# Forward pass of a hybrid transformer with attention, PEER and feed-forward layers

A Trainium2 kernel in Tile, and a series of changes to it. Each change is traced through the code, then its result is given.

The kernel runs eight stages in sequence on an activation `x` that stays in SBUF, while `Stream` brings the weights in as 128-row chunks of up to 1024 columns. Each chunk is loaded into one of three `wraw` slots, rounded by ScalarE into a `whi` slot, and its remainder is put by VectorE into a `wlo` slot; a product is three matmuls over these halves. PSUM has four `w` slots for short results and four `acc` slots for long sums. Attention heads and expert queries are generators in `self.live`, which `self.step()` advances one `yield` at a time between weight chunks. Tile orders tile accesses and hands out slots, but tiles cut from a `Region` are slices of one larger tile and rotate by a counter alone.

## The inputs

The reference program's inputs, by name, type and shape:

~~~text
x: float32 [1, 256, 1024]
c: float32 [1, 1024]
positions: int32 [1, 256]
mod_w: float32 [2, 1024, 6144]
mod_b: float32 [2, 6144]
norm_g: float32 [2, 2, 1024]
gla_w_in: float32 [1, 1024, 3088]
gla_w_g2: float32 [1, 16, 512]
gla_b_g2: float32 [1, 512]
gla_norm_g: float32 [1, 256]
gla_w_out: float32 [1, 1024, 1024]
kv_mod_w: float32 [1024, 2048]
kv_mod_b: float32 [2048]
kv_norm_g: float32 [1024]
kv_w: float32 [1024, 512]
swa_w_q: float32 [1, 1024, 1024]
swa_sinks: float32 [1, 16]
swa_w_out: float32 [1, 1024, 1024]
peer_w_q: float32 [2, 1024, 2048]
peer_subkeys: float32 [2, 2, 128, 128]
peer_u: float32 [2, 16384, 1024]
peer_v: float32 [2, 16384, 1024]
final_norm_g: float32 [1024]
c_2: float32 [1, 1024]
positions_2: int32 [1, 256]
mod_w_2: float32 [2, 1024, 6144]
mod_b_2: float32 [2, 6144]
norm_g_2: float32 [2, 4, 1024]
ffn_w1_2: float32 [2, 1024, 4096]
ffn_w2_2: float32 [2, 4096, 1024]
a_w_in_2: float32 [1, 1024, 3080]
a_b_gates_2: float32 [1, 8]
a_head_norm_2: float32 [1, 4, 256]
a_w_out_2: float32 [1, 1024, 1024]
b_w_qa_2: float32 [1, 1024, 384]
b_q_norm_2: float32 [1, 384]
b_w_qb_2: float32 [1, 384, 1536]
b_w_o_2: float32 [1, 1024, 1024]
kv_mod_w_2: float32 [1024, 2048]
kv_mod_b_2: float32 [2048]
kv_norm_2: float32 [1024]
w_dkv_2: float32 [1024, 320]
kv_lora_norm_2: float32 [256]
w_ukv_2: float32 [256, 2048]
~~~

## The kernel

This version passes the check below. Parts that the changes do not touch are left out, as marked.

~~~python
from collections import deque
from contextlib import ExitStack
import numpy as np
import concourse.bass as bass
import concourse.tile as tile
from concourse import act_sets, mybir
from concourse._compat import with_exitstack
F32 = mybir.dt.float32
F32R = mybir.dt.float32r
I32 = mybir.dt.int32
U32 = mybir.dt.uint32
AF = mybir.ActivationFunctionType
ALU = mybir.AluOpType
X = mybir.AxisListType.X
PSUM = bass.MemoryType.PSUM
TABLES = {n: i for i, n in enumerate(act_sets.set_names())}
T = 256
D = 1024
KD = D // 128
EPS = 1e-6
NEG = -1.0e30
GROUP, LEAD = 4, 4
COLS = {}
# ... lines 24 to 33 left out
NCOL = COLS["_n"]
CONST = {"_n": 0}
# ... lines 36 to 43 left out
def _constants():
# ... lines 45 to 48 left out
    out["iota"] = np.tile(f, (128, 1))
# ... lines 50 to 74 left out
def _inv_freqs():
# ... lines 76 to 85 left out
    return c1, c2
def _om(w):
    k, n = w.shape
    w = w.reshape(k // 128, 128, n // 128, 128)
    return [w[:, :, j].transpose(1, 0, 2).reshape(128, k) for j in range(n // 128)]
def _kom(w):
    k, n = w.shape
    b = w.reshape(k // 128, 128, n // 128, 128).transpose(1, 0, 2, 3).reshape(128, -1)
    return [b[:, i:i + 1024] for i in range(0, b.shape[1], 1024)]
def _km(w):
    return [w[k:k + 128] for k in range(0, w.shape[0], 128)]
def _pad(w, n):
    return np.concatenate([w, np.zeros((w.shape[0], n - w.shape[1]), w.dtype)], 1)
def _weight_chunks(a):
    c = []
    def zipped(*lists):
        return [x for group in zip(*lists) for x in group]
    w = a["gla_w_in"][0]
    c += zipped(_km(w[:, 2048:3072]), _km(w[:, 1024:2048]))
    c += _om(_pad(w[:, 3072:3088], 128))
    c += zipped(_om(w[:, 512:1024]), _om(w[:, :512]))
    c += _km(a["gla_w_out"][0])
    def peer(l):
        q = a["peer_w_q"][l]
        r = _kom(q[:, :384]) + _kom(q[:, 384:896]) + _om(q[:, 896:])
        u = a["peer_u"][l].reshape(128, 128, 8, 128)
        v = a["peer_v"][l].reshape(128, 128, 1024)
        r += [u[:, j].transpose(2, 1, 0).reshape(128, 1024) for j in range(128)]
        r += [v[:, j] for j in range(128)]
        return r
    c += peer(0)
    kv = a["kv_w"]
    c += _kom(kv)
    heads = []
    for j in range(8):
        lo = 8 * (j // 4) + j % 4
        heads += [lo, lo + 4]
    wq = a["swa_w_q"][0].reshape(D, 16, 64)[:, heads].reshape(D, D)
    wo = a["swa_w_out"][0].reshape(16, 64, D)[heads].reshape(D, D)
    c += _kom(wq[:, :256]) + _om(wq[:, 256:])
    c += _km(wo)
    c += peer(1)
    def ffn(l):
        w1 = a["ffn_w1_2"][l]
        r = _kom(w1[:, :128 * GROUP])
        w1 = _om(w1)
        w2 = _km(a["ffn_w2_2"][l])
        r += w1[GROUP:LEAD]
        for j in range(32):
            r += w1[j + LEAD:j + LEAD + 1] + [w2[j]]
        return r
    w = a["a_w_in_2"][0]
    kq = [x for h in range(0, 512, 128) for x in (w[:, 512 + h:640 + h], w[:, h:h + 128])]
    c += _kom(np.concatenate([np.repeat(w[:, 3072:3080], 32, axis=1)] + kq[:2], 1))
    c += _km(w[:, 1024:2048])
    c += [x for m in kq[2:] for x in _om(m)]
# ... lines 142 to 171 left out
WIDTHS = _widths()
MOD_ORDER = []
def _mods(base, parts):
    for q in parts:
        MOD_ORDER.extend(range(base + 8 * q, base + 8 * q + 8))
# ... lines 177 to 197 left out
    def col(v):
        return np.asarray(v).reshape(-1, 128).T
# ... lines 200 to 214 left out
class Stream:
    RAW, HI, LO = 3, 3, 3
# ... lines 217 to 223 left out
    def load(self, upto):
        while self.nd < min(upto, len(WIDTHS)):
            i, w = self.nd, WIDTHS[self.nd]
            t = self.k.wpool.tile([128, 1024], F32, name="wraw", bufs=self.RAW)
# ... lines 228 to 231 left out
    def high(self, upto):
        while self.nh < min(upto, len(WIDTHS)):
            i, w = self.nh, WIDTHS[self.nh]
            t = self.k.wpool.tile([128, 1024], F32R, name="whi", bufs=self.HI)
            self.nc.scalar.copy(t[:, :w], self.raw[i][:, :w])
            self.hi[i] = t
            self.nh += 1
    def low(self, upto):
        while self.nl < min(upto, len(WIDTHS)):
            i, w = self.nl, WIDTHS[self.nl]
            t = self.k.wpool.tile([128, 1024], F32R, name="wlo", bufs=self.LO)
            self.nc.vector.tensor_sub(t[:, :w], self.raw.pop(i)[:, :w], self.hi[i][:, :w].bitcast(F32))
            self.lo[i] = t
            self.nl += 1
    def prepare(self, ahead=0):
        i = self.at + ahead
        self.high(i + self.HI)
        self.low(i + self.LO)
        self.load(i + self.LO + self.RAW)
    def next(self, budget=1400, prepare=True):
        i = self.at
        if prepare:
            self.prepare()
            self.k.pump(budget)
        self.at += 1
        return self.hi.pop(i), self.lo.pop(i)
# ... lines 258 to 260 left out
    def tile(self, shape, dtype, name=None, tag=None, bufs=1):
        n = int(np.prod(shape[1:]))
        key = tag or name
        if key not in self.tags:
            self.tags[key] = ([self.cut(n) for _ in range(bufs)], [0])
        tiles, at = self.tags[key]
        at[0] += 1
        t = tiles[at[0] % bufs]
        return t if dtype == F32 else t.bitcast(dtype)
# ... lines 270 to 273 left out
class Stats:
# ... lines 275 to 278 left out
    def add(self, src, scale=1.0):
        q = self.pool.tile([128, T], F32, name="sq", tag="sq" + self.tag, bufs=6)
        self.k.nc.scalar.activation(q, src, AF.Square, scale=scale)
        self.squares.append((self.seen, q))
        self.seen += 1
# ... lines 284 to 305 left out
    def close(self):
        self.total()
        return self.rstd()
    def rstd(self):
        nc, k = self.k.nc, self.k
        r = k.keep.tile([128, T], F32, name="r", tag="r") if self.dst is None else self.dst
# ... lines 312 to 314 left out
class Fold:
    def __init__(self, k, pool, a, b, squares=None, name="xa", second=None, prep=()):
        self.k, self.a, self.second, self.prep = k, a, second, prep
        nc = k.nc
        self.x = [pool.tile([128, KD, T + 2], F32R, name=name + n, tag=name + n) for n in "hl"]
# ... lines 320 to 329 left out
    def tile(self, d):
        nc, k = self.k.nc, self.k
        hi, lo = (t[:, d, :T] for t in self.x)
        a = self.a[:, d:d + 1]
        nc.scalar.activation(hi, k.x[:, d], AF.Copy, scale=a)
        for i, st in enumerate(self.stats):
            st.add(k.x[:, d], self.second[:, d:d + 1] if i else 1.0)
        self.end()
        self.late = lambda: nc.vector.scalar_tensor_tensor(lo, k.x[:, d], a, hi.bitcast(F32), op0=ALU.mult,
                                                           op1=ALU.subtract)
        if d % 2:
            for st in self.stats:
                st.pairs(2)
        k.prepare(self.prep, d)
    def end(self):
        if self.late is not None:
            self.late()
        self.late = None
    def close(self):
        nc, k = self.k.nc, self.k
        if self.second is None:
            k.r = self.stats[0].close()
            return k.r
        st = self.stats[1]
        st.total()
        r = k.late.tile([128, T], F32, name="r2")
        nc.scalar.activation(r, st.ss, AF.Ln, scale=1.0 / D, bias=k.eps2)
        nc.scalar.activation(r, r, AF.Exp, scale=-0.5)
        return r
class Kernel:
# ... lines 360 to 397 left out
    def col(self, name, i=0, n=1):
        o = COLS[name][0] + i
        return self.cols[:, o:o + n]
    def const(self, name, pool):
        o, n = CONST[name]
        t = pool.tile([128, n], F32, name="c_" + name)
        self.nc.sync.dma_start(t, self.ins["const"][:, o:o + n])
        return t
    def pw(self, shape):
        return self.psum.tile(shape, F32, name="w", tag="w", bufs=4)
    def pacc(self):
        return [self.psum.tile([128, 512], F32, name="acc", tag="acc", bufs=4) for _ in range(4)]
# ... lines 410 to 412 left out
    def mm3(self, out, l, r, start, stop):
# ... lines 414 to 417 left out
        mm(out, ll, rh, start=False, stop=stop, skip_group_check=True)
    def linear(self, out, x, chunk, n=KD, at=0):
        wh, wl = chunk
        for k in range(n):
            s = slice((at + k) * 128, (at + k + 1) * 128)
            self.mm3(out, (wh[:, s], wl[:, s]), (x[0][:, k], x[1][:, k]), k == 0, k == n - 1)
    def linears(self, outs, x, each=lambda: None):
        n = len(outs)
        for c in range(n):
            wh, wl = self.w.next()
            for k in range(8 * c // n, (8 * c + 7) // n + 1):
                js = [j for j in range(n) if 8 * c <= k * n + j < 8 * c + 8]
                for ws, xs in ((wh, x[0]), (wl, x[0]), (wh, x[1])):
                    for j in js:
                        i = k * n + j - 8 * c
                        self.nc.tensor.matmul(outs[j], ws[:, i * 128:(i + 1) * 128], xs[:, k],
                                              start=k == 0 and ws is wh and xs is x[0],
                                              stop=k == KD - 1 and xs is x[1], skip_group_check=True)
            each()
    def first_linears(self, outs, f):
        r = []
        left = [len(outs)]
        def each():
            left[0] -= 1
            if left[0] == 1:
                self.w.prepare()
                r.append(f.close())
        self.linears(outs, f.x, each)
        return r[0]
    def accumulate(self, acc, chunk, x, first, last, each=lambda d: None):
        wh, wl = chunk
        for d in range(8):
            s = slice(d * 128, (d + 1) * 128)
            self.mm3(self.part(acc, d), (wh[:, s], wl[:, s]), x, first and d % 2 == 0, last)
            if d % 2:
                each(d - 1)
                each(d)
    def tokens(self, acc, x, chunk, k, first, last):
        wh, wl = chunk
        for b in range(2):
# ... lines 458 to 463 left out
    def mods(self, lo, hi, pool, bufs, ahead=2, each=False, c=None):
        tiles = {}
        def load(n):
            if n < hi:
                tiles[n] = pool.tile([128, D], F32, name="mraw", tag="mraw", bufs=bufs)
# ... lines 469 to 489 left out
    def load_c(self, name, pool):
        self.cact = pool.tile([128, D], F32, name="cact", tag="cact")
# ... lines 492 to 495 left out
    def act_c(self):
        self.nc.scalar.activation(self.cact, self.cact, AF.Silu)
        self.tables("natural_log_exp_and_others")
    def tables(self, name):
        nc = self.nc
        nc.scalar.add_instruction(mybir.InstLoadActFuncSet(name=nc.get_next_instruction_name(),
                                                           act_func_set_id=TABLES[name]))
    def rstd(self, pool, srcs, dim, between):
        st = Stats(self, pool, dim, len(srcs))
        for s in srcs:
            st.add(s)
        between()
        return st.close()
    def gain(self, pool, sc, g, name):
        a = pool.tile([128, 8], F32, name=name, tag=name)
        self.nc.vector.scalar_tensor_tensor(a, self.modc[:, sc:sc + 8], 1.0, g, op0=ALU.add,
                                            op1=ALU.mult)
        return a
    def pair(self, pool, n, name, bufs=1):
        return (pool.tile([128, n, T], F32R, name=name + "h", tag=name + "h", bufs=bufs),
                pool.tile([128, n, T], F32R, name=name + "l", tag=name + "l", bufs=bufs))
    def prepare(self, plan, d):
        w = self.w
        for ahead, dh, dl in plan:
            if d == dh:
                w.high(w.at + ahead + w.HI)
            if d == dl:
                w.prepare(ahead)
    def normed(self, pool, srcs, r, a, b, name, after=lambda d: None, prep=((0, 3, 3),)):
        nc = self.nc
        h = self.pair(pool, len(srcs), name) if isinstance(name, str) else name
        late = None
        for d, s in enumerate(srcs):
            late = self.normed_tile(pool, s, r, a[:, d:d + 1], None if b is None else b[:, d:d + 1], h, d, late)
            after(d)
            self.prepare(prep, d)
        late()
        return h
    def gained(self, h, srcs, g):
        nc = self.nc
        for d in range(srcs.shape[1]):
            nc.scalar.activation(h[0][:, d], srcs[:, d], AF.Copy, scale=g[:, d:d + 1])
            nc.vector.scalar_tensor_tensor(h[1][:, d], srcs[:, d], g[:, d:d + 1], h[0][:, d].bitcast(F32),
                                           op0=ALU.mult, op1=ALU.subtract)
    def columns(self, pool, r, name):
        p = self.pw([128, 2, 128])
        for b in range(2):
            self.nc.tensor.transpose(p[:, b], r[:, b * 128:(b + 1) * 128], self.ident)
        c = pool.tile([128, 2], F32, name=name)
        self.nc.vector.tensor_copy(c, p[:, :, 0])
        return c
    def normed_tile(self, pool, s, r, a, b, h, d, between=None):
        nc = self.nc
        t = pool.tile([128, T], F32, name="nt", tag="nt", bufs=3)
# ... lines 550 to 562 left out
        return low
    def xs(self):
        return [self.x[:, d] for d in range(KD)]
    def split(self, pool, src, shape, name, bufs=2):
        h = pool.tile(shape, F32R, name=name + "h", tag=name + "h", bufs=bufs)
        l = pool.tile(shape, F32R, name=name + "l", tag=name + "l", bufs=bufs)
# ... lines 569 to 574 left out
    def add_gated(self, acc, x, g, a, b, second=None, prep=()):
        self.folds = ExitStack()
        F = self.folds.enter_context(self.tc.tile_pool(name=f"fold{g}", bufs=1, side="right", reuse_waits="tile"))
        f = Fold(self, F, a, b, F, second=second, prep=prep)
        chunk = self.w.next(prepare=False)
        self.w.prepare(-1)
        f.shift()
        def each(d):
            self.nc.vector.scalar_tensor_tensor(self.x[:, d], self.part(acc, d), self.modc[:, g + d:g + d + 1],
                                                self.x[:, d], op0=ALU.mult, op1=ALU.add)
            f.tile(d)
        self.accumulate(acc, chunk, x, False, True, each)
        f.end()
        self.f = f
    def add_sandwich(self, pool, acc, x, g, gn):
        nc = self.nc
        gg = self.late.tile([128, 8], F32, name="gg", tag="gg")
        nc.vector.tensor_mul(gg, self.modc[:, g:g + 8], gn)
        y = self.late.tile([128, KD, T], F32, name="y", tag="y")
        chunk = self.w.next(prepare=False)
        self.w.prepare(-1)
        st = Stats(self, pool, D, KD, self.late.tile([128, T], F32, name="ry", tag="ry"))
        def each(d):
            st.add(self.part(acc, d))
            if d % 2:
                st.pairs(2)
        self.accumulate(acc, chunk, x, False, True, each)
        st.total()
        def evacuate(*ds):
            for d in ds:
                nc.scalar.activation(y[:, d], self.part(acc, d), AF.Copy, scale=gg[:, d:d + 1])
        self.w.high(self.w.at + self.w.HI)
        evacuate(0, 1)
        for d in (2, 3, 4):
            nc.vector.tensor_scalar(y[:, d], self.part(acc, d), gg[:, d:d + 1], None, op0=ALU.mult)
        self.w.prepare()
        self.sandwich = y, st.rstd(), evacuate
    def refresh(self, s, between=lambda: None):
        y, r, _ = self.sandwich
        n = s.stop - s.start
# ... lines 615 to 617 left out
    def fold(self, pool, a, b, prep=()):
        f = Fold(self, pool, a, b, pool, prep=prep)
        evacuate = self.sandwich[2]
        for s in (slice(0, 1), slice(1, 2), slice(2, 4), slice(4, 6), slice(6, 8)):
# ... lines 622 to 626 left out
            for d in range(s.start, s.stop):
                f.tile(d)
# ... lines 629 to 632 left out
    def folded(self, pool, p, r, dst, func=AF.Identity, bias=None, scale=1.0):
        nc = self.nc
        t = pool.tile([128, T], F32, name="ft", tag="ft", bufs=2)
        c = pool.tile([128, 1], F32, name="fc", tag="fc", bufs=2)
        nc.vector.tensor_mul(t, p[:, :T], r)
        if bias is None:
            nc.vector.tensor_scalar(c, p[:, T:T + 1], scale, None, op0=ALU.mult)
        else:
            nc.vector.tensor_add(c, p[:, T:T + 1], bias)
        nc.scalar.activation(dst, t, func, bias=c, scale=scale)
# ... lines 643 to 673 left out
    def rotate(self, pool, ps, rot, cos, sin, outs, xs=None):
        nc = self.nc
        if xs is None:
            xs = pool.tile([128, T], F32, name="rx", tag="rx", bufs=3)
# ... lines 678 to 681 left out
        t = pool.tile([128, T], F32, name="rt", tag="rt", bufs=2)
# ... lines 683 to 687 left out
    def run(self):
        nc, tc, ctx = self.nc, self.tc, self.ctx
        self.wpool = ctx.enter_context(tc.tile_pool(name="wpool", bufs=1))
        self.keep = ctx.enter_context(tc.tile_pool(name="keep", bufs=1))
        self.psum = ctx.enter_context(tc.tile_pool(name="psum", bufs=1, space=PSUM))
        ctx.enter_context(tc.manual_schedule())
        self.w = Stream(self, self.ins["weights"])
        self.x = self.keep.tile([128, KD, T], F32, name="x")
        for d in range(0, KD, 4):
            nc.sync.dma_start(self.x[:, d:d + 4], self.ins["x"][:, d:d + 4])
        self.cols = self.keep.tile([128, NCOL], F32, name="cols")
        nc.sync.dma_start(self.cols, self.ins["cols"])
        self.modc = self.keep.tile([128, 224], F32, name="modc")
        self.ones = self.keep.tile([128, 128], F32, name="ones")
        nc.vector.memset(self.ones, 1.0)
        self.eps = self.keep.tile([128, 1], F32, name="eps")
        nc.vector.memset(self.eps, EPS)
        self.eps2 = self.keep.tile([128, 1], F32, name="eps2")
        nc.vector.memset(self.eps2, EPS * EPS)
        self.one = self.ones[:, 0:1]
        stages = (
            ("gla", self.gla), ("peer0", lambda: self.peer(0)), ("swa", self.swa),
            ("peer1", lambda: self.peer(1)),
            ("mlstm", self.mlstm), ("ffn0", lambda: self.ffn(0)),
            ("mla", self.mla), ("ffn1", lambda: self.ffn(1)),
        )
        for name, fn in stages:
# ... lines 715 to 720 left out
    def step(self):
        for g in list(self.live):
            try:
                next(g)
            except StopIteration:
                self.live.remove(g)
    def head_norm(self, P, o, scale, ss):
        junk = P.tile([128, 256], F32, name="junk", tag="junk", bufs=2)
# ... lines 729 to 765 left out
    def gla(self):
        with self.tc.tile_pool(name="gla", bufs=1, reuse_waits="tile") as P:
            self._gla(P)
    def _gla(self, P):
        nc, w = self.nc, self.w
        H = 4
        v = P.tile([128, 2, D], F32, name="v")
        gs = P.tile([128, 2, D], F32, name="gs")
# ... lines 774 to 780 left out
        ga = P.tile([128, 8], F32, name="ga")
        for k in range(KD):
# ... lines 783 to 804 left out
            if k == 0:
# ... lines 806 to 808 left out
                wg2 = P.tile([128, 512], F32, name="wg2")
                nc.gpsimd.memset(wg2, 0.0)
                nc.sync.dma_start(wg2[:16], self.ins["w_g2"])
                reset = P.tile([128, H, 4, 64], F32, name="reset")
                nc.gpsimd.memset(reset, 1.0)
                nc.gpsimd.memset(reset[:, :, :, 0:1], 0.0)
                sc = P.tile([128, H, 2, 128], F32, name="sc")
                nc.gpsimd.memset(sc, 0.0)
                kd = P.tile([128, H, 2, 2, 128], F32, name="kd")
                nc.gpsimd.memset(kd, 0.0)
                qz = P.tile([128, H, 2, 2, 128], F32, name="qz")
# ... lines 820 to 822 left out
        gl = P.tile([128, T], F32, name="gl")
        ks = P.tile([128, H, T], F32, name="ks")
        qs = P.tile([128, H, T], F32, name="qs")
        E1 = P.tile([128, H, T], F32, name="E1")
        E2 = P.tile([128, H, T], F32, name="E2")
        E3 = P.tile([128, H, T], F32, name="E3")
        b = P.tile([128, H, 4, 64], F32, name="b")
        dec = P.tile([128, H, 4], F32, name="dec")
        S = P.tile([128, H, 3, 256], F32, name="S")
        o = P.tile([128, H, 2, 256], F32, name="o")
        ss = P.tile([128, H, 2], F32, name="ss")
        rr = P.tile([128, H, 2], F32, name="rr")
# ... lines 835 to 838 left out
        nb = P.tile([128, 4], F32, name="nb")
# ... lines 840 to 930 left out
    def peer(self, l):
        nc, tc, w = self.nc, self.tc, self.w
        base = 48 * l
        with tc.tile_pool(name=f"peer{l}", bufs=1, reuse_waits="tile") as Q, ExitStack() as first:
            AG = [None, Q.tile([128, 128 - self.NA, T], F32, name="AG")]
            with tc.tile_pool(name=f"peeru{l}", bufs=1, reuse_waits="tile") as P:
                self._peer_u(P, AG, l, base, first)
            with tc.tile_pool(name=f"peerv{l}", bufs=1, reuse_waits="tile") as P:
                mods = self.mods(*((40, 112) if l == 0 else (112, 186)), P, 3, c=("c1", "c2")[l])
                acc = self.pacc()
                wp, ahead = {}, 0
                for j in range(127):
                    if j == 2:
                        self.start_mods(mods, 0.62)
                    while ahead < min(128, j + 2):
                        wp[ahead] = self.split(P, self.ag(AG, ahead), [128, T], "W", 3)
                        ahead += 1
                    if j == self.NA + 14:
                        first.close()
                        self.late = self.later.enter_context(tc.tile_pool(name=f"late{l}", bufs=1, side="right",
                                                                          reuse_waits="tile"))
                        self.rotary = [self.late.tile([128, T], F32, name=n) for n in ("cos", "sin")]
                        if l == 1:
                            root = P.tile([128, KD], F32, name="root")
                            nc.scalar.activation(root, self.col("final_g", 0, 8), AF.Square)
                            nc.scalar.activation(root, root, AF.Ln, bias=self.eps)
                            nc.scalar.activation(root, root, AF.Exp, scale=0.5)
                        if l == 0:
                            scratch = [AG[1][:, i] for i in range(3)]
                            scratch[0] = scratch[0].bitcast(I32)
                            self.bg.append(self.rope("inv1", *self.rotary, scratch))
                    self.accumulate(acc, w.next(), wp.pop(j), j == 0, False)
                self.finish_mods()
                self.tables("natural_log_exp_and_others")
                if l == 0:
                    a = self.gain(P, 104, self.col("kv_norm_g", 0, 8), "na")
                    self.add_gated(acc, wp.pop(127), base + 40, a, self.modc[:, 96:104], prep=((0, 4, 4),))
                else:
                    a = self.gain(P, 120, self.col("norm_g2", 0, 8), "na")
                    nc.vector.tensor_mul(a, a, self.col("final_g", 0, 8))
                    self.add_gated(acc, wp.pop(127), base + 40, a, self.modc[:, 112:120],
                                   root, prep=((0,3,4),))
    NA = 26
    def ag(self, AG, j):
        return AG[0][:, j] if j < self.NA else AG[1][:, j - self.NA]
    def _peer_u(self, P, AG, l, base, front):
        nc, w, tc = self.nc, self.w, self.tc
        R = Region(AG[1][:, 0:8].rearrange("p a t -> p (a t)"))
        a = self.gain(P, base + 32, self.col("norm_g", 16 * l + 8, 8), "pa")
        h = self.pair(P, KD, "h")
        tail = AG[1][:, 90 - self.NA:].rearrange("p a t -> p (a t)")
        S = tail[:, 0:4096].rearrange("p (b h s n) -> p b h s n", b=2, h=8, s=2)
        Z = Region(tail[:, 4096:])
        t4 = lambda n, name, dt=F32: Z.tile([128, n], dt, name)
        bhsk = lambda t: t.rearrange("p (b h s k) -> p b h s k", b=2, h=8, s=2)
        sk = t4(256, "sk").rearrange("p (s n) -> p s n", s=2)
        nc.sync.dma_start(sk, self.ins["subkeys"][l])
        V, I, If = bhsk(t4(512, "V")), bhsk(t4(512, "I", U32)), bhsk(t4(512, "If"))
        C = t4(256, "C").rearrange("p (b h k) -> p b h k", b=2, h=8)
        CI = t4(256, "CI", U32).rearrange("p (b h k) -> p b h k", b=2, h=8)
        CJ = t4(64, "CJ", U32).rearrange("p (s b k) -> p s b k", s=2, b=2)
        PA = t4(64, "PA").rearrange("p (s b k) -> p s b k", s=2, b=2)
        IS = t4(512, "IS").rearrange("p (b s h k) -> p b s h k", b=2, s=2, h=8)
# ... lines 994 to 996 left out
        gT = P.tile([128, 2, T], F32, name="gT")
        iT = P.tile([128, 2, T], F32, name="iT")
# ... lines 999 to 1068 left out
        def place():
            iota4 = self.iota[:, None, :].to_broadcast([128, 4, 128])
            made = {}
            for n in range(T // 4 + 2):
# ... lines 1073 to 1088 left out
                if n < T // 4:
                    o1 = P.tile([128, 4, 128], F32, name="o1", tag="o1", bufs=2)
                    o2 = P.tile([128, 4, 128], F32, name="o2", tag="o2", bufs=2)
# ... lines 1092 to 1107 left out
        def query(i, p, r=None):
            q = Z.tile([128, T], F32, "q", bufs=4)
            if r is None:
                nc.scalar.copy(q, p)
            else:
                self.folded(R, p, r, q)
            yield
            ps = self.pw([128, 2, 128])
            for b in range(2):
                nc.tensor.matmul(ps[:, b], q[:, b * 128:(b + 1) * 128], sk[:, i % 2], start=True, stop=True)
            nc.scalar.copy(S[:, :, i // 2, i % 2], ps)
            if i % 2:
                self.bg.append(topk_head(i // 2))
                if i == 15:
                    self.bg.append(TK)
            yield
        TK, PL = topk_end(), place()
# ... lines 1125 to 1128 left out
        AG[0] = front.enter_context(tc.tile_pool(name=f"first{l}", bufs=1, side="right", reuse_waits="tile")
                                    ).tile([128, self.NA, T], F32, name="AGf")
        def first(d):
            if 0 <= d < 0 + 3:
                self.live.append(query(d - 0, outs[d - 0], r))
                next(self.live[-1])
        self.normed(R, self.xs(), r, a, self.modc[:, base + 24:base + 32], h, first, ((0,1,3),(1,4,6)))
        outs = [b[:, :T] for b in acc]
        self.linears(outs, h)
        for i, p in enumerate(outs):
            self.live.append(query(3 + i, p))
        self.step()
        for i in range(7, 16):
            p = self.pw([128, T])
            if i == 9:
                self.tables("gelu_and_others")
            self.linear(p, h, w.next(1800))
            self.live.append(query(i, p))
            self.step()
        def evac(j, p):
            n = done["tokens"]
            if n < T:
                nc.scalar.activation(self.ag(AG, j)[:, n:], p[:, n:], AF.Gelu)
            if n:
                ge = P.tile([128, T], F32, name="ge", tag="ge", bufs=2)
                nc.scalar.activation(ge[:, :n], p[:, :n], AF.Gelu)
                ag = self.ag(AG, j)
                nc.vector.tensor_mul(ag[:, :n], ag[:, :n], ge[:, :n])
            done["tiles"] = j + 1
        prev = None
        for j in range(128):
            if j == 90:
                self.finish(TK)
            if TK not in self.bg and not self.live and PL is not None:
                if next(PL, None) is None:
                    PL = None
            ch = w.next()
            p = self.pw([128, T])
            self.linear(p, h, ch)
            self.step()
            if prev is not None:
                evac(*prev)
# ... lines 1171 to 1174 left out
    def swa(self):
        with self.tc.tile_pool(name="swa", bufs=1, reuse_waits="tile") as P:
            self._swa(P)
    def _swa(self, P):
# ... lines 1179 to 1181 left out
        kz = P.tile([128, 4, T], F32, name="kz")
        nc.gpsimd.memset(kz, 0.0)
        vz = P.tile([128, 4, 2, 128], F32, name="vz")
        nc.gpsimd.memset(vz, 0.0)
        a2 = self.gain(P, 56, self.col("norm_g", 16, 8), "qa")
        f = self.f
        outs = [self.pw([128, T + 2]) for _ in range(3)]
        outs.append(self.psum.tile([128, 512], F32, name="acc", tag="acc", bufs=4)[:, :T + 2])
        r = self.first_linears(outs, f)
        h = self.normed(P, self.xs(), r, a2, self.modc[:, 48:56], "h")
        self.folds.close()
        cos, sin = self.rotary
        ks = P.tile([128, 2, T], F32, name="ks")
        vs = P.tile([128, 2, T], F32, name="vs")
        def keys(i):
            self.folded(P, outs[i], r, ks[:, i])
            yield
            yield from self.rotate(P, None, rot, cos, sin, [(slice(0, 64), kz[:, 2 * i]),
                                                            (slice(64, 128), kz[:, 2 * i + 1])], ks[:, i])
        def values(i):
# ... lines 1202 to 1209 left out
            yield
        self.live += [keys(0), keys(1), values(0), values(1)]
        oT = self.pair(P, 8, "oT")
        def attend(j, p):
            q = P.tile([128, T], F32, name="q", tag="q", bufs=4)
            yield from self.rotate(P, p, rot, cos, sin, [(slice(0, 128), q)])
            sm = P.tile([128, 2, 384], F32, name="sm", tag="sm", bufs=4)
            st = P.tile([128, 2, 12], F32, name="st", tag="st", bufs=4)
            kv = 2 * (j // 4)
            heads = (8 * (j // 4) + j % 4, 8 * (j // 4) + j % 4 + 4)
            for e in range(2):
                ps = self.pw([128, 384])
                nc.tensor.matmul(ps[:, 0:128], q[:, 0:128], kz[:, kv + e, 0:128], start=True, stop=True)
                nc.tensor.matmul(ps[:, 128:384], q[:, 128:256], kz[:, kv + e], start=True, stop=True)
                nc.vector.scalar_tensor_tensor(sm[:, e], ps, 0.125, mask, op0=ALU.mult, op1=ALU.add)
            yield from self.softmax(P, sm, st, [self.col("sinks", hd) for hd in heads])
            pT = yield from self.transposed(P, sm)
            po = self.pw([128, T])
            for e in range(2):
                nc.tensor.matmul(po[:, :128], vz[:, kv + e, 0], pT[e][:, 0], start=e == 0, stop=e == 1)
            for e in range(2):
                nc.tensor.matmul(po[:, 128:], vz[:, kv + e, 0], pT[e][:, 1], start=e == 0, stop=False)
                nc.tensor.matmul(po[:, 128:], vz[:, kv + e, 1], pT[e][:, 2], start=False, stop=e == 1)
            nc.scalar.copy(oT[0][:, j], po)
            nc.vector.tensor_sub(oT[1][:, j], po, oT[0][:, j].bitcast(F32))
            yield
        outs2 = [self.psum.tile([128, T], F32, name="acc", tag="acc", bufs=4) for _ in range(2)]
        self.linears(outs2, h, self.step)
        self.live += [attend(j, p) for j, p in enumerate(outs2)]
        self.step()
        acc = self.pacc()
        for n in range(2, 15):
            if n < 8:
                p = self.pw([128, T])
                self.linear(p, h, w.next())
                self.live.append(attend(n, p))
            else:
                i = n - 8
                self.accumulate(acc, w.next(), (oT[0][:, i], oT[1][:, i]), i == 0, False)
            self.step()
        assert not self.live
        self.add_gated(acc, (oT[0][:, 7], oT[1][:, 7]), 48 + 16,
                       self.gain(P, 80, self.col("norm_g", 24, 8), "ua"), self.modc[:, 72:80], prep=())
    def softmax(self, P, sm, st, sinks):
        nc = self.nc
        rm = st[:, :, 0:3]
        parts = [(e, b, (slice(0, 128), slice(128, 384))[b]) for e in range(2) for b in range(2)]
        nc.vector.tensor_reduce(rm, sm.rearrange("p e (m k) -> p e m k", m=3), axis=X, op=ALU.max)
        nc.vector.tensor_tensor(rm[:, :, 1:2], rm[:, :, 1:2], rm[:, :, 2:3], op=ALU.max)
        if sinks is not None:
            for e in range(2):
                nc.vector.tensor_scalar(rm[:, e, 0:2], rm[:, e, 0:2], sinks[e], None, op0=ALU.max)
            for e in range(2):
                nc.vector.tensor_scalar(st[:, e, 8:10], rm[:, e, 0:2], sinks[e], -1.0, op0=ALU.subtract,
                                        op1=ALU.mult)
        nc.vector.tensor_scalar(st[:, :, 4:6], rm[:, :, 0:2], -1.0, None, op0=ALU.mult)
        yield
        for e, b, s in parts:
            nc.scalar.activation(sm[:, e, s], sm[:, e, s], AF.Exp, bias=st[:, e, 4 + b:5 + b],
                                 accum_out=st[:, e, 6 + b:7 + b])
        if sinks is not None:
            nc.scalar.activation(st[:, :, 8:10], st[:, :, 8:10], AF.Exp)
            nc.vector.tensor_add(st[:, :, 6:8], st[:, :, 6:8], st[:, :, 8:10])
        nc.vector.reciprocal(st[:, :, 10:12], st[:, :, 6:8])
        yield
        for e, b, s in parts:
            nc.scalar.activation(sm[:, e, s], sm[:, e, s], AF.Copy, scale=st[:, e, 10 + b:11 + b])
        yield
    def transposed(self, P, sm):
        nc, out = self.nc, []
        for e in range(2):
            pt = self.pw([128, 3, 128])
            for m in range(3):
                nc.tensor.transpose(pt[:, m], sm[:, e, m * 128:(m + 1) * 128], self.ident)
            t = P.tile([128, 3, 128], F32, name="pT", tag="pT", bufs=4)
            nc.scalar.copy(t, pt)
            out.append(t)
        yield
        return out
# ... lines 1289 to 1293 left out
    def mlstm(self):
        with self.tc.tile_pool(name="mlstm", bufs=1, reuse_waits="tile") as P, ExitStack() as later:
            self._mlstm(P, later)
    def _mlstm(self, P, later):
        nc, w = self.nc, self.w
        H = 4
        cmask = self.const("cmask", P)
        sel = self.const("sel", P)
        reset = P.tile([128, 4, 64], F32, name="reset")
        nc.gpsimd.memset(reset, 1.0)
        nc.gpsimd.memset(reset[:, :, 0:1], 0.0)
        low = P.tile([128, 4, 64], F32, name="low")
        nc.gpsimd.memset(low, 0.0)
        nc.gpsimd.memset(low[:, :, 0:1], -3.0e38)
        kd = P.tile([128, H, 2, 2, 128], F32, name="kd")
        nc.gpsimd.memset(kd, 0.0)
        qz = P.tile([128, H, 2, 2, 128], F32, name="qz")
        nc.gpsimd.memset(qz, 0.0)
        v = P.tile([128, 2, H, 258], F32, name="v")
        nc.gpsimd.memset(v[:, :, :, 256:258], 1.0)
        mp = P.tile([128, 5], F32, name="mp")
        nc.gpsimd.memset(mp, 0.0)
        ip = P.tile([128, 4, 64], F32, name="ip")
        fp = P.tile([128, 4, 64], F32, name="fp")
        flat = lambda t: t.rearrange("p c s -> p (c s)")
        ks = P.tile([128, H, T], F32, name="ks")
        qs = P.tile([128, H, T], F32, name="qs")
        A = P.tile([128, 4, 64], F32, name="A")
        B = P.tile([128, 4, 64], F32, name="B")
        rows = P.tile([128, 2, 4, 64], F32, name="rows")
        M, W = rows[:, 0], rows[:, 1]
        three = P.tile([128, 2, 4, 64], F32, name="three")
        wk, fl = three[:, 0], three[:, 1]
        cc = P.tile([128, 3, 2, H], F32, name="cc")
        ss = P.tile([128, H, 2], F32, name="ss")
        rr = P.tile([128, H, 2], F32, name="rr")
        dn = P.tile([128, H, 2], F32, name="dn")
        dec = P.tile([128, H, 4], F32, name="dec")
# ... lines 1332 to 1360 left out
        def head(hd):
# ... lines 1362 to 1366 left out
            E = P.tile([128, 2, 128], F32, name="E", tag="E", bufs=4)
# ... lines 1368 to 1420 left out
        outs += [self.psum.tile([128, 512], F32, name="acc", tag="acc", bufs=4)[:, :T + 2] for _ in range(2)]
# ... lines 1422 to 1424 left out
        P2 = later.enter_context(self.tc.tile_pool(name="mlstm2", bufs=1, reuse_waits="tile"))
        S = P2.tile([128, H, 3, 258], F32, name="S")
        o = P2.tile([128, H, 2, 256], F32, name="o")
        gs = P2.tile([128, 2, D], F32, name="gs")
        oT = self.pair(P2, 8, "oT")
        self.late = self.later.enter_context(self.tc.tile_pool(name="sandwich", bufs=1, side="right",
                                                               reuse_waits="tile"))
        a = self.gain(P, 120, self.col("norm_g2", 0, 8), "ma")
        nc.vector.tensor_mul(a, a, self.col("final_g", 0, 8))
# ... lines 1434 to 1468 left out
        for e in range(2):
            acc = [self.psum.tile([128, 512], F32, name="acc", tag="acc", bufs=4) for _ in range(2)]
# ... lines 1471 to 1492 left out
    def ffn(self, l):
        nc, w = self.nc, self.w
        base = 112 + 48 * l
        with self.tc.tile_pool(name=f"ffn{l}", bufs=1, reuse_waits="tile") as P:
            a = self.gain(P, base + 32, self.col("norm_g2", 32 * l + 16, 8), "fa")
            f = self.fold(P, a, self.modc[:, base + 24:base + 32], ((1,4,6),))
            def square(p):
                z = P.tile([128, T], F32, name="z", tag="z", bufs=4)
# ... lines 1501 to 1503 left out
                h, l = (P.tile([128, T], F32R, name="y" + n, tag="y" + n, bufs=LEAD + 1) for n in "hl")
# ... lines 1505 to 1510 left out
            outs.append(self.psum.tile([128, 512], F32, name="acc", tag="acc", bufs=4)[:, :T + 2])
            r = self.first_linears(outs, f)
            y = deque()
            def linear():
                p = self.pw([128, T + 2])
                self.linear(p, f.x, w.next())
                return p
# ... lines 1518 to 1549 left out
    def mla(self):
        with self.tc.tile_pool(name="mla", bufs=1, reuse_waits="tile") as P:
            self._mla(P)
    def _mla(self, P):
# ... lines 1554 to 1556 left out
        kr = P.tile([128, 2, T], F32, name="kr")
# ... lines 1558 to 1566 left out
        for d in range(KD):
            f2.tile(d)
        f2.end()
        ck = P.tile([128, 2, T], F32, name="ck")
        kx = P.tile([128, T], F32, name="kx")
        st = Stats(self, P, 256, 2, P.tile([128, T], F32, name="rk"))
# ... lines 1573 to 1575 left out
        def parts():
            for i in range(2):
                self.folded(P, outs[i], r, ck[:, i])
                st.add(ck[:, i])
            self.gained(cn, ck, self.col("kv_lora", 0, 2))
            yield
            self.folded(P, outs[2], r, kx)
            yield
            yield from self.rotate(P, None, rot, cos, sin, [(slice(0, 64), kr[:, 0]), (slice(64, 128), kr[:, 1])],
                                   kx)
        self.live.append(parts())
        self.linears(outs2, f2.x, self.step)
        rk = st.close()
        qa = P.tile([128, 3, T], F32, name="qa3")
        st = Stats(self, P, 384, 3, P.tile([128, T], F32, name="rq"))
        qn = self.pair(P, 3, "qn")
        kn = P.tile([128, 8, T], F32, name="kn")
        for i in range(2):
            ch = w.next()
            for j in range(2):
                p = self.psum.tile([128, 2, T], F32, name="acc", tag="acc", bufs=4)
                for e in range(2):
                    self.linear(p[:, e], cn, ch, 2, 4 * j + 2 * e)
                k = 4 * i + 2 * j
                nc.vector.tensor_tensor(kn[:, k:k + 2], p, rk[:, None, :].to_broadcast([128, 2, T]), op=ALU.mult)
            self.step()
        for j in range(3):
            self.folded(P, outs2[j], r, qa[:, j])
            st.add(qa[:, j])
        st.pairs()
        self.gained(qn, qa, self.col("b_q_norm", 0, 3))
        rkc = self.columns(P, rk, "rkc")
        v = P.tile([128, 2, D], F32, name="v")
# ... lines 1609 to 1615 left out
        def attend(j, p, q2):
            qr = P.tile([128, T], F32, name="qr", tag="qr", bufs=3)
            yield from self.rotate(P, p, rot, cos, sin, [(slice(0, 128), qr)])
            sm = P.tile([128, 2, 384], F32, name="sm", tag="sm", bufs=4)
            st = P.tile([128, 2, 12], F32, name="st", tag="st", bufs=4)
            for e in range(2):
                hd = 2 * j + e
                ps = self.pw([128, 384])
                nc.tensor.matmul(ps[:, 0:128], q2[:, e, 0:128], kn[:, hd, 0:128], start=True, stop=False)
                nc.tensor.matmul(ps[:, 0:128], qr[:, 0:128], kr[:, e, 0:128], start=False, stop=True)
                nc.tensor.matmul(ps[:, 128:384], q2[:, e, 128:256], kn[:, hd], start=True, stop=False)
                nc.tensor.matmul(ps[:, 128:384], qr[:, 128:256], kr[:, e], start=False, stop=True)
                for b, s in enumerate((slice(0, 128), slice(128, 384))):
                    nc.vector.scalar_tensor_tensor(sm[:, e, s], ps[:, s], rqc[:, b:b + 1], mask[:, s],
                                                   op0=ALU.mult, op1=ALU.add)
            yield from self.softmax(P, sm, st, None)
            pT = yield from self.transposed(P, sm)
            for e in range(2):
                hd = 2 * j + e
                s = slice(hd * 128, (hd + 1) * 128)
                po = self.pw([128, T])
                nc.tensor.matmul(po[:, :128], v[:, 0, s], pT[e][:, 0], start=True, stop=True)
                nc.tensor.matmul(po[:, 128:], v[:, 0, s], pT[e][:, 1], start=True, stop=False)
                nc.tensor.matmul(po[:, 128:], v[:, 1, s], pT[e][:, 2], start=False, stop=True)
                nc.scalar.copy(oT[0][:, hd], po)
                nc.vector.tensor_sub(oT[1][:, hd], po, oT[0][:, hd].bitcast(F32))
            yield
        for j in range(4):
            q2 = P.tile([128, 2, T], F32, name="q2", tag="q2", bufs=3)
            ch = w.next()
            pr = self.pw([128, T])
            self.linear(pr, qn, ch, 3, 0)
            p = self.pw([128, T])
            self.linear(p, qn, ch, 3, 3)
            self.live.append(attend(j, pr, q2))
            self.step()
            if j == 0:
                rq = st.close()
            nc.scalar.copy(q2[:, 0], p)
            p = self.pw([128, T])
            self.linear(p, qn, w.next(), 3, 0)
            nc.scalar.copy(q2[:, 1], p)
            if j == 0:
                rqc = self.columns(P, rq, "rqc")
                nc.vector.tensor_scalar(rqc, rqc, 192.0 ** -0.5, None, op0=ALU.mult)
            self.step()
        acc = self.pacc()
        for j in range(7):
            self.accumulate(acc, w.next(), (oT[0][:, j], oT[1][:, j]), j == 0, False)
            self.step()
        assert not self.live
        self.add_sandwich(P, acc, (oT[0][:, 7], oT[1][:, 7]), 160 + 16, self.col("norm_g2", 40, 8))
@with_exitstack
def body(ctx: ExitStack, tc: tile.TileContext, ins, out, dump=None, stop=None):
    Kernel(ctx, tc, ins, out, dump, stop).run()
# ... lines 1671 to 1681 left out
def kernel(**inputs):
# ... lines 1683 to 1686 left out
    for name, v in _arrays(inputs).items():
        v = np.ascontiguousarray(v)
        arrays[f"in_{name}_dram"] = v
        ins[name] = nc.dram_tensor(f"in_{name}_dram", v.shape, mybir.dt.from_np(v.dtype),
                                   kind="ExternalInput").ap()
    out = nc.dram_tensor("out_0_dram", (128, KD, T), F32, kind="ExternalOutput").ap()
# ... lines 1693 to 1698 left out
~~~

## The check

Each version is built for the chip and then run in the instruction-level simulator with its race detector on. The run must end, and the outputs must be finite and agree with the reference within bounds. A version can fail by a data race (a PSUM bank conflict among them), a semaphore race, a deadlock, NaN or inf, wrong values, a read of memory that it has not written, or a refusal by the build. The simulator fills memory that was never written with NaN and refuses most reads of bytes that still belong to an earlier tile. Tile gives a tile its slot at its first write; tiles of one tag take their slots in the order in which the code first writes them, while other ready work may be reordered; a deadlock over slots is found when the kernel is built.

## Change 1, to the kernel above

~~~diff
--- before.py
+++ after.py
@@ -122,7 +122,7 @@
         heads += [lo, lo + 4]
     wq = a["swa_w_q"][0].reshape(D, 16, 64)[:, heads].reshape(D, D)
     wo = a["swa_w_out"][0].reshape(16, 64, D)[heads].reshape(D, D)
-    c += _kom(wq[:, :256]) + _om(wq[:, 256:])
+    c += _kom(wq[:, :384]) + _om(wq[:, 384:])
     c += _km(wo)
     c += peer(1)
     def ffn(l):
@@ -1188,7 +1188,7 @@
         outs = [self.pw([128, T + 2]) for _ in range(3)]
         outs.append(self.psum.tile([128, 512], F32, name="acc", tag="acc", bufs=4)[:, :T + 2])
         r = self.first_linears(outs, f)
-        h = self.normed(P, self.xs(), r, a2, self.modc[:, 48:56], "h")
+        h = self.normed(P, self.xs(), r, a2, self.modc[:, 48:56], "h", prep=((0,3,3),))
         self.folds.close()
         cos, sin = self.rotary
         ks = P.tile([128, 2, T], F32, name="ks")
@@ -1232,20 +1232,23 @@
                 nc.tensor.matmul(po[:, 128:], vz[:, kv + e, 1], pT[e][:, 2], start=False, stop=e == 1)
             nc.scalar.copy(oT[0][:, j], po)
             nc.vector.tensor_sub(oT[1][:, j], po, oT[0][:, j].bitcast(F32))
-            yield
-        outs2 = [self.psum.tile([128, T], F32, name="acc", tag="acc", bufs=4) for _ in range(2)]
+        outs2 = [self.psum.tile([128, T], F32, name="acc", tag="acc", bufs=4) for _ in range(3)]
         self.linears(outs2, h, self.step)
-        self.live += [attend(j, p) for j, p in enumerate(outs2)]
+        self.live += [attend(j, p) for j, p in enumerate(outs2[:2])]
         self.step()
+        self.step()
+        p = outs2[2]
         acc = self.pacc()
-        for n in range(2, 15):
+        for n in range(3, 15):
             if n < 8:
-                p = self.pw([128, T])
-                self.linear(p, h, w.next())
-                self.live.append(attend(n, p))
+                q = self.pw([128, T])
+                self.linear(q, h, w.next())
             else:
                 i = n - 8
                 self.accumulate(acc, w.next(), (oT[0][:, i], oT[1][:, i]), i == 0, False)
+            if n < 9:
+                self.live.append(attend(n - 1, p))
+                p = q
             self.step()
         assert not self.live
         self.add_gated(acc, (oT[0][:, 7], oT[1][:, 7]), 48 + 16,
~~~

The change projects three query blocks through `linears`, drops `attend`'s last `yield`, adds a `self.step()` and starts each later `attend` one iteration after its projection. Two things are to be checked: whether three `outs2` tiles get `acc` slots while `outs[3]` is still held, and whether every `attend` has written `oT` before `accumulate` reads it and has left `self.live` by the assert.

The tag `acc` has `bufs=4`. The four tiles of `peer`'s `self.pacc()` are last read by the `scalar_tensor_tensor` in `add_gated`, coded before `_swa` begins. `outs[3]` takes one of those slots and `outs2` the other three. `linears` uses three chunks and `n` 3 to 7 five, matching `_kom(wq[:, :384])` and `_om(wq[:, 384:])`. In the loop at most two of the four `w` slots hold projections, and `ps`, `pt` and `po` are each read by instructions coded right after them.

In the kernel above, `attend(0)` is called once before the loop and at `n` 2 to 7. That kernel passes, so seven calls reach the `oT` write. Here `attend(0)` gets two calls before the loop and five at `n` 3 to 7, again seven; `attend(1)` gets the same seven. Each later `attend(j)` starts at `n = j + 1` and is called through `n = j + 7`, seven times, before `accumulate` reads slice `j` at `n = j + 8`.

`attend(7)` is called at `n` 8 to 14, before `add_gated`. With the last `yield` gone, the call that writes `oT` also raises `StopIteration`, so `step` removes it and the assert holds.

Verdict: it passes the check.

Result: the version passed the check.

## Change 2, to the kernel above

~~~diff
--- before.py
+++ after.py
@@ -973,7 +973,7 @@
     NA = 26
     def ag(self, AG, j):
         return AG[0][:, j] if j < self.NA else AG[1][:, j - self.NA]
-    def _peer_u(self, P, AG, l, base, front):
+    def _peer_u(self, P, AG, l, base, first):
         nc, w, tc = self.nc, self.w, self.tc
         R = Region(AG[1][:, 0:8].rearrange("p a t -> p (a t)"))
         a = self.gain(P, base + 32, self.col("norm_g", 16 * l + 8, 8), "pa")
@@ -1106,7 +1106,7 @@
                     made[n] = (o1, o2)
                 yield 1e9
         def query(i, p, r=None):
-            q = Z.tile([128, T], F32, "q", bufs=4)
+            q = Z.tile([128, T], F32, "q", bufs=3)
             if r is None:
                 nc.scalar.copy(q, p)
             else:
@@ -1126,14 +1126,14 @@
         r = self.first_linears(outs, self.f)
         self.folds.close()
         self.later.close()
-        AG[0] = front.enter_context(tc.tile_pool(name=f"first{l}", bufs=1, side="right", reuse_waits="tile")
+        AG[0] = first.enter_context(tc.tile_pool(name=f"first{l}", bufs=1, side="right", reuse_waits="tile")
                                     ).tile([128, self.NA, T], F32, name="AGf")
-        def first(d):
-            if 0 <= d < 0 + 3:
-                self.live.append(query(d - 0, outs[d - 0], r))
-                next(self.live[-1])
-        self.normed(R, self.xs(), r, a, self.modc[:, base + 24:base + 32], h, first, ((0,1,3),(1,4,6)))
-        outs = [b[:, :T] for b in acc]
+        for i, p in enumerate(outs):
+            self.live.append(query(i, p, r))
+        self.step()
+        self.normed(R, self.xs(), r, a, self.modc[:, base + 24:base + 32], h)
+        self.tables("gelu_and_others")
+        outs = [b[:, :T] for b in acc[:3]]
         self.linears(outs, h)
         for i, p in enumerate(outs):
             self.live.append(query(3 + i, p))
~~~

The change starts the first three peer queries before `normed`, uses default `prep`, passes three `acc` tiles to `linears`, cuts `q` to three buffers and loads the gelu table earlier. Two things are to be checked: whether the chunks `linears` and the following loop consume match the `peer` weight layout and yield all sixteen queries, and whether each `q` is read before its buffer is rewritten.

`peer` stores the query weights as 3 + 4 + 9 chunks: `_kom(q[:, :384])`, `_kom(q[:, 384:896])` and `_om(q[:, 896:])`. `first_linears` takes three. `linears` now gets `acc[:3]`, so it takes three of the four next chunks and indexes blocks as `k * 3 + j` where the layout is `k * 4 + j`. The loop `for i in range(7, 16)` takes nine. That is 15 of 16 chunks, and the queries started are 0 to 2, 3 to 5 and 7 to 15.

Query 6 never runs. `S[:, :, i // 2, i % 2]` is filled by query `i`, so `S[:, :, 3, 0]` gets no scores. Query 7 is odd and appends `topk_head(3)`, which works on head 3's scores. `S` is a view of the tail of `AG[1]`, which `evac` fills only from tile 90 on, after `self.finish(TK)`. The top-k therefore reads bytes that `AG` never wrote.

The three `q` buffers hold: in each `self.step()` the older queries' matmuls precede the new writes. The misindexed, shifted weights are a second fault.

Verdict: it reads memory that it has not written, or goes out of bounds.

Result: the version read memory that it had not written, or went out of bounds.

~~~text
RuntimeError: Attempt to read data for sbuf tensor AG_1469 (id: 223) accessed memory that's potentially conflicting with
  - reset_193 (line 812, id: 44)
~~~

## Change 3, on top of change 1

~~~diff
--- before.py
+++ after.py
@@ -1188,7 +1188,7 @@
         outs = [self.pw([128, T + 2]) for _ in range(3)]
         outs.append(self.psum.tile([128, 512], F32, name="acc", tag="acc", bufs=4)[:, :T + 2])
         r = self.first_linears(outs, f)
-        h = self.normed(P, self.xs(), r, a2, self.modc[:, 48:56], "h", prep=((0,3,3),))
+        h = self.normed(P, self.xs(), r, a2, self.modc[:, 48:56], "h", prep=((0,1,3),(1,4,6)))
         self.folds.close()
         cos, sin = self.rotary
         ks = P.tile([128, 2, T], F32, name="ks")
~~~

The change gives the `normed` call in `_swa` a two-part `prep`, which splits and loads one weight chunk further ahead during normalisation. Two things are to be checked: whether the matmuls that free the `whi` and `wlo` slots taken at `d` 4 and 6 need only `h` tiles finished by then, and whether those matmuls can get their `acc` slots for `outs2` while `outs[3]` is held.

Let i be the next chunk; `first_linears` has already split i and i+1. The entry `(0,1,3)` adds i+2, in slots of a chunk whose matmuls are coded. At `d` 4 `w.high` asks for chunk i+3; with `HI = 3` that means the `whi` slot of chunk i. At `d` 6 `w.prepare(1)` asks likewise for `wlo`. Chunk i's matmuls come later, in `linears`: with three outputs its eight blocks cover `k` 0 to 2. They read `h` tiles 0, 1 and 2. By `d` 4 the high halves 0 to 4 are coded, and so are the low halves 0 to 3, because each `late` is handed to the next `normed_tile`. Nothing they read stands behind the waiting copy or subtraction.

Those matmuls open all three `outs2` tiles at `k` 0. `acc` has four slots, and the four tiles of `peer` were last read in `add_gated`. `outs[3]` took one and three remain, so no step of `values` is needed first. TensorE can run chunk i, which frees both slots.

Verdict: it passes the check.

Result: the version passed the check.

## Change 4, to the kernel above

~~~diff
--- before.py
+++ after.py
@@ -528,7 +528,8 @@
         for d, s in enumerate(srcs):
             late = self.normed_tile(pool, s, r, a[:, d:d + 1], None if b is None else b[:, d:d + 1], h, d, late)
             after(d)
-            self.prepare(prep, d)
+            if d == 3:
+                self.w.prepare()
         late()
         return h
     def gained(self, h, srcs, g):
~~~

The change makes `normed` call `self.w.prepare()` at `d == 3` for every caller, in place of following its `prep` argument. Two things are to be checked: whether the `whi` and `wlo` slots asked for at that point belong to chunks whose matmuls come earlier in the code, and whether `w.next()` in `linears` still prepares the chunk that `_peer_u`'s `(1,4,6)` entry used to prepare.

The default `prep` was `((0, 3, 3),)`: at `d` 3 `w.high(w.at + 0 + w.HI)` and then `w.prepare(0)`, whose own `high` has the same bound. For callers using the default, `self.w.prepare()` therefore does the same work. In `_peer_u`, let i be the next chunk. `first_linears` called `self.w.prepare()` when one chunk was left, which split chunks up to i+1. At `d` 3 only chunk i+2 is new. With three slots it takes those of chunk i-1, whose matmuls `first_linears` has already coded. The load of chunk i+5 takes the `wraw` slot of i+2, which the `low` just before it reads last.

The entry `(1,4,6)` used to prepare chunk i+3. `linears` over four outputs uses that chunk at `c` 3. At `c` 1, `w.next()` runs `prepare` with `at` equal to i+1, so `high` and `low` reach i+3, in the slots of chunk i, whose matmuls were coded at `c` 0. The chunk is ready two turns before its use, and no slot waits on later code.

Verdict: it passes the check.

Result: the version passed the check.

## Change 5, to the kernel above

~~~diff
--- before.py
+++ after.py
@@ -1106,7 +1106,7 @@
                     made[n] = (o1, o2)
                 yield 1e9
         def query(i, p, r=None):
-            q = Z.tile([128, T], F32, "q", bufs=4)
+            q = Z.tile([128, T], F32, "q", bufs=3)
             if r is None:
                 nc.scalar.copy(q, p)
             else:
~~~

The change reduces the rotating `q` buffers that `query` cuts from `Z` from four to three. Two things are to be checked: whether each query started in the `self.step()` after `linears` keeps its `q` intact until its own matmuls read it, and whether the `q` of queries 7 to 15 is likewise read before its buffer comes round again.

`Region.tile` adds one to `at[0]` and returns `tiles[at[0] % bufs]`, a slice of `AG[1]`, with no slot to wait for. Query number n thus gets buffer (n+1) % 3. Each query writes `q` in its first call and reads it by matmul in its second. Queries 0 to 2 make their first call inside `normed`. After `linears`, queries 3 to 6 are appended and one `self.step()` runs all seven in order: 0, 1 and 2 make their reads, then 3, 4, 5 and 6 write buffers 1, 2, 0 and 1.

Query 6 therefore overwrites query 3's `q` before the next `self.step()` gives query 3 its matmuls. Tile orders the accesses as coded, so there is no race: query 3 simply reads query 6's vector, and `S[:, :, 1, 1]` receives scores for the wrong query.

Queries 7 to 15 are appended one per step. The older generators come first in `self.live`, so each pending `q` is read before the next write, and three buffers are enough there. Head 1's wrong scores select the wrong experts for the tokens, so the output differs from the reference.

Verdict: it gives wrong values.

Result: the version gave wrong values.

~~~text
output 0 (1, 256, 1024): relative error 4.702e-01 (under 2e-2 is asked for); farthest at (0, 218, 522): 5.9229841232299805 for -6.891268253326416
~~~
